# A change to a kernel

A Trainium2 kernel in raw Bass. Each change is traced through the code before it is run; then its result is given, and at the end why.

## The inputs

From the reference program:

~~~python
D_MODEL = 2048
BATCH = 1
SEQ = 256
DEPTH = 1
NSA_HEADS = 16
NSA_KV_HEADS = 4
NSA_Q_PER_KV = NSA_HEADS // NSA_KV_HEADS
NSA_HEAD_DIM = 128
CMP_BLOCK = 32
CMP_STRIDE = 16
SLC_BLOCK = 64
SLC_TOP = 16
WINDOW = 512
Q_BLOCK = 128
ROPE_THETA = 500000.0
ROPE_DIM = NSA_HEAD_DIM // 4
SSM_D_INNER = D_MODEL
SSM_HEAD_DIM = 64
SSM_HEADS = SSM_D_INNER // SSM_HEAD_DIM
SSM_GROUPS = 4
SSM_HEADS_PER_GROUP = SSM_HEADS // SSM_GROUPS
SSM_STATE = 128
SSM_CONV = 4
SSM_CHUNK = 128
SSM_CONV_CH = SSM_D_INNER + 2 * SSM_GROUPS * SSM_STATE
PEER_HEADS = 8
PEER_N_KEYS = 128
PEER_N_EXPERTS = PEER_N_KEYS * PEER_N_KEYS
PEER_D_KEY = 256
PEER_TOPK = 16
TOKEN_BLOCK = 128
Q_COLS = NSA_HEADS * NSA_HEAD_DIM
KV_COLS = 3 * 2 * NSA_KV_HEADS * NSA_HEAD_DIM
NSA_GATE_COLS = 3 * NSA_HEADS
Z_COLS = SSM_D_INNER
XBC_COLS = SSM_CONV_CH
DT_COLS = SSM_HEADS
MERGE_COLS = 2 * D_MODEL
IN_SIZES = (Q_COLS, KV_COLS, NSA_GATE_COLS, Z_COLS, XBC_COLS, DT_COLS, MERGE_COLS)
EPS = 1e-6
~~~

The reference program's inputs, by name, type and shape:

~~~text
x: float32 [1, 256, 2048]
attn_norm: float32 [1, 2048]
w_in: float32 [1, 2048, 14416]
gate_bias: float32 [1, 2, 2048]
nsa_cmp_pos: float32 [1, 2, 32, 128]
nsa_cmp_w1: float32 [1, 2, 4096, 128]
nsa_cmp_b1: float32 [1, 2, 128]
nsa_cmp_w2: float32 [1, 2, 128, 128]
ssm_conv_w: float32 [1, 4, 3072]
ssm_conv_b: float32 [1, 3072]
ssm_dt_bias: float32 [1, 32]
ssm_a_log: float32 [1, 32]
ssm_d: float32 [1, 32]
ssm_norm: float32 [1, 2048]
w_branch_nsa: float32 [1, 2048, 2048]
w_branch_ssm: float32 [1, 2048, 2048]
w_out: float32 [1, 2048, 2048]
ffn_norm: float32 [1, 2048]
peer_w_q: float32 [1, 2048, 2048]
peer_sub_keys: float32 [1, 8, 2, 128, 128]
peer_u: float32 [1, 16384, 2048]
peer_v: float32 [1, 16384, 2048]
final_norm: float32 [2048]
~~~

## The kernel

This version passes the check below. Parts that the changes do not touch are left out, as marked.

~~~python
from contextlib import ExitStack
import numpy as np
import concourse.bass as bass
from concourse import mybir
from concourse.alu_op_type import AluOpType as ALU
ACT = mybir.ActivationFunctionType
AX = mybir.AxisListType
F32 = mybir.dt.float32
F32R = mybir.dt.float32r
U32 = mybir.dt.uint32
ds = bass.ds
P = 128
D = 2048
KT = D // P
S = 256
# ... lines 16 to 18 left out
PIECE = 1024
HKT = KT // 2
HEADS, GROUPS, RPG, HD = 16, 4, 4, 128
SCALE = HD ** -0.5
CB, CS = 32, 16
NC = S // CS - CB // CS + 1
ROPE = HD // 4
THETA = 500000.0
SH, SG, SHG, SP_, SN, CHUNK = 32, 4, 8, 64, 128, 128
CONV = 4
XT_T, XBC_T, Z_T, MG_T = 16, 24, 16, 32
PH, TOPK, NKEY = 8, 16, 128
# ... lines 31 to 34 left out
T_A, T_B = 0, QKV_A
T_ATT = T_B + QKV_B
T_SSD = T_ATT + ATT_T
T_BN = T_SSD + SSD_T
T_BS, T_WO, T_WQ = T_BN + KT, T_BN + 2 * KT, T_BN + 3 * KT
# ... lines 40 to 45 stand in the diff
A_Q, A_VT, A_GD, A_K, A_VTOK, A_XBC, A_Z, A_MG = (k * KB for k in (0, 16, 24, 32, 48, 56, 80, 96))
A_END = 128 * KB
C_IDENT, C_IOTA, C_ONES, C_TRI = 0, P, 2 * P, 3 * P
C_KEEP = 4 * P
C_ROT, C_COS, C_SIN, C_MASK, C_CB, C_C01 = 0, P, P + S, P + 2 * S, P + 3 * S, P + 3 * S + 2 * NC
C_PHASE = P + 3 * S + 4 * NC
V_AN, V_SN, V_GB, V_CW, V_FN, V_ON, V_CB, V_B1, V_DS, V_POS, V_DTB, V_AL = (
    0, 16, 32, 64, 160, 176, 192, 216, 218, 234, 298, 330)
V_END = 362
def shape_constants():
    keep = np.zeros((P, C_KEEP), np.float32)
# ... lines 57 to 61 left out
    phase = np.zeros((P, C_PHASE), np.float32)
    half = ROPE // 2
    for d in range(half):
        phase[d + half, C_ROT + d] = -1
        phase[d, C_ROT + d + half] = 1
    inv = np.float32(THETA) ** (-np.arange(half, dtype=np.float32) / np.float32(half))
# ... lines 68 to 77 left out
class Tile:
    def __init__(self, i, k, c):
        self.i, self.k, self.c = i, k, c
    def times(self, m, a=0):
        return self.i * (self.k * m) + (self.c * m + a)
    def half(self, a=0):
        return self.i * (self.k // 2) + (self.c // 2 + a)
    def __add__(self, n):
        return Tile(self.i, self.k, self.c + n)
def wait(eng, sem, value):
    if not isinstance(value, int) or value > 0:
        eng.wait_ge(sem, value)
class Steps:
    def __init__(self, eng, sem):
        self.eng, self.sem, self.base, self.n, self.at = eng, sem, 0, 0, 0
    def mark(self, ins):
        self.n += 1
        ins.then_inc(self.sem, 1)
    def wait(self):
        self.eng.wait_ge(self.sem, self.base + self.n)
    def __call__(self, ins):
        self.mark(ins)
        self.wait()
    def apart(self, ins):
        self(ins)
        self.eng.nop(nofuse=True)
    def turns(self, first, end, per, body):
        start = self.n
        with self.eng.Fori(first, end) as i:
            self.base, self.n = i * per + (start - first * per), 0
            body(i)
            assert self.n == per, (self.n, per)
        self.base, self.n = 0, start + (end - first) * per
def build(nc, a, stop=99):
    with ExitStack() as ctx:
        def sb(name, shape, dt=F32, stack=ctx):
            return stack.enter_context(nc.sbuf_tensor(name, shape, dt))
        def sem(name):
            return ctx.enter_context(nc.semaphore(name))
        with ExitStack() as early:
            act1_hi = sb("act1_hi", [P, KT * S], F32R, early)
            act1_lo = sb("act1_lo", [P, KT * S], F32R, early)
        arena = sb("arena", [P, A_END])
# ... lines 121 to 127 stand in the diff
        raw = sb("raw", [P, 4 * PIECE])
        w_hi = sb("w_hi", [P, 4 * PIECE], F32R)
# ... lines 130 to 135 stand in the diff
        def ar(at, n):
# ... lines 137 to 144 stand in the diff
        cos_t, sin_t = ar(phase_at + C_COS, S), ar(phase_at + C_SIN, S)
        mask_t = ar(phase_at + C_MASK, S)
        cmp_bias = ar(phase_at + C_CB, 2 * NC)
        cmp_01 = ar(phase_at + C_C01, 2 * NC)
        raw_landed = [sem(f"raw_landed{k}") for k in range(4)]
        hi_ready, lo_ready = sem("hi_ready"), sem("lo_ready")
        piece_used, tile_evicted = sem("piece_used"), sem("tile_evicted")
        v_step, a_step, p_step = sem("v_step"), sem("a_step"), sem("p_step")
        par_in, x_in, w1_in, phase_in = sem("par_in"), sem("x_in"), sem("w1_in"), sem("phase_in")
        E = {}
        def ev(name):
            if name not in E:
                E[name] = sem(name)
            return E[name]
        for name in ("sq_ready", "sum_ready", "var_ready", "root_ready", "h_ready", "h_hi", "h_split",
# ... lines 160 to 166 left out
                     "seg_ready", "seg_exp", "m_ready", "c_exp", "c_ready", "state", "state_kept", "y_sum",
                     "y_used", "g_ready", "gsq_ready", "gsum", "gsum_kept",
                     "gvar", "groot", "gn_ready", "gn_hi", "g_split",
                     "gate_ready", "merged", "merged_hi", "merged_lo", "res_in", "x2_ready", "x2g_hi", "x2g_lo",
# ... lines 171 to 178 stand in the diff
        @block.sync
        def _(sp):
            def load(src, n_before, q, i, k, m):
                slot = m % 4
                wait(sp, lo_ready, i * k + (n_before + m - 3))
                sp.dma_start(piece_ap(raw, slot), src[ds(i * k + m, 1)].rearrange("a p n -> (a p) n"))\
                  .then_inc(raw_landed[slot], 16)
            before = 0
            for name, n in (("w_in", 2 * T_BN), ("w_mix", 8 * KT), ("u", 2 * NKEY), ("v", 2 * NKEY)):
# ... lines 188 to 192 left out
                with sp.Fori(first, n // 4) as i:
                    for m in range(4):
                        load(a[name], before, None, i, 4, m)
                before += n
# ... lines 197 to 206 stand in the diff
                slot = (T.c % 2) * 2 + h
                hi, lo = piece_ap(w_hi, slot), piece_ap(w_lo, slot % 2)
                pe.wait_ge(hi_ready, T.times(2, h + 1))
                for n, (w, x) in enumerate(((hi, hi_rhs), (hi, lo_rhs), (lo, hi_rhs))):
                    if n == 2:
                        pe.wait_ge(lo_ready, T.times(2, h + 1))
                    for k in range(HKT):
                        kt = h * HKT + k
                        mm = pe.matmul(out, w[:, k * P:(k + 1) * P], x[:, kt * S:(kt + 1) * S],
                                       start=(h == 0 and n == 0 and k == 0), stop=(h == 1 and n == 2 and k == HKT - 1))
                mm.then_inc(piece_used, 1)
            def tile(T, hi_rhs, lo_rhs):
                wait(pe, tile_evicted, T.times(1, -1))
                for h in range(2):
                    half_tile(T, h, bank[T.c % 2][:, 0:S], hi_rhs, lo_rhs)
            def stage(T0, n, hi_rhs, lo_rhs):
                first = 0
                if T0 == 0:
                    tile(Tile(0, 2, 0), hi_rhs, lo_rhs)
                    tile(Tile(0, 2, 1), hi_rhs, lo_rhs)
                    first = 1
                with pe.Fori(first, n // 2) as i:
                    for m in range(2):
                        tile(Tile(i, 2, T0 + m), hi_rhs, lo_rhs)
# ... lines 231 to 245 left out
            for n in range(4):
                for g in range(GROUPS):
                    b, tt = n // 2, n % 2
                    mm = pe.transpose(bank[2 + n][:, g * P:(g + 1) * P],
                                      ar(A_VT + (b * GROUPS + g) * S + tt * P, P), ident)
                mm.then_inc(ev("v_turned"), 1)
            for n in range(4):
                src = ar(A_GD + (n // 2) * S + (n % 2) * P, P)
                mm = pe.transpose(bank[6][:, n * P:(n + 1) * P], src, ident)
            mm.then_inc(ev("g_turned"), 1)
            for c in range(2):
# ... lines 257 to 263 left out
                for l in range(CB):
                    mm = pe.matmul(bank[1][:, 0:1], w1[:, l * P:(l + 1) * P],
                                   par[:, V_POS + c * CB + l:V_POS + c * CB + l + 1],
                                   start=(l == 0), stop=(l == CB - 1))
                mm.then_inc(ev("hid_sum"), 1)
# ... lines 269 to 273 left out
            for g in range(GROUPS):
                mm = pe.matmul(bank[6][0:NC, g * P:(g + 1) * P], hid[1][:, g * NC:(g + 1) * NC], w2[:, P:2 * P],
                               start=True, stop=True)
            mm.then_inc(ev("cmp_out"), 1)
# ... lines 278 to 282 left out
            def attention_turn(i, first):
# ... lines 284 to 290 left out
                def scores(hh):
# ... lines 292 to 298 left out
                    for tt in range(TT):
                        mm = pe.matmul(bank[2][:, tt * NC:(tt + 1) * NC], q[:, tt * P:(tt + 1) * P],
                                       kc_group(i), start=True, stop=True)
                    mm.then_inc(ev("scores"), 1)
                def turn_p(hh):
# ... lines 304 to 313 left out
                    for tt in range(TT):
                        mm = pe.transpose(bank[6][0:NC, S + tt * P:S + (tt + 1) * P],
                                          pr[:, 3 * S + tt * NC:3 * S + (tt + 1) * NC], ident)
                    mm.then_inc(ev("p_turned"), 1)
# ... lines 318 to 364 left out
            def ssd_turn(i, first):
# ... lines 366 to 369 left out
                for c in range(2):
                    for t in range(4):
                        mm = pe.transpose(bank[2 + c][:, t * P:(t + 1) * P],
                                          xs_stage[:, t * S + c * P:t * S + (c + 1) * P], ident)
                mm.then_inc(ev("x_turned"), 1)
                pe.transpose(bank[6][:, 0:P], b_stage[:, 0:P], ident)
                for c in range(2):
                    mm = pe.matmul(bank[6][:, (1 + c) * P:(2 + c) * P], b_stage[:, c * P:(c + 1) * P],
                                   c_stage[:, c * P:(c + 1) * P], start=True, stop=True)
                mm.then_inc(ev("b_turned"), 1)
                tile(T, act0_hi, act0_lo)
                for c in range(2):
# ... lines 382 to 384 left out
                    for n in range(2):
                        mm = pe.matmul(bank[4 + n][:, :], ones, ebuf[c][:, n * 512:(n + 1) * 512],
                                       start=True, stop=True)
                    mm.then_inc(ev("acsb"), 1)
# ... lines 389 to 398 left out
                for t in range(4):
                    b, at = bank[2 + t // 2], (t % 2) * S
                    for r in (2 * t, 2 * t + 1):
                        rows = slice((r % 2) * SP_, (r % 2 + 1) * SP_)
# ... lines 403 to 407 left out
                        mm = pe.matmul(b[rows, at + P:at + S], xde[:, head], cs_buf[:, r * P:(r + 1) * P],
                                       start=False, stop=True)
                mm.then_inc(ev("y_sum"), 1)
                tile(T + 4, act0_hi, act0_lo)
                pe.wait_ge(ev("gsq_ready"), i + 1)
                for t in range(4):
                    mm = pe.matmul(bank[7][:, 0:S], ones, cs_buf[:, t * S:(t + 1) * S], start=(t == 0), stop=(t == 3))
                mm.then_inc(ev("gsum"), 1)
# ... lines 416 to 429 left out
            stage(T_WQ, KT, act0_hi, act0_lo)
            if stop < 5:
                return
            pe.wait_ge(tile_evicted, T_U)
            pe.wait_ge(ev("subk_in"), 16)
            qp, subk = ar(A_MG + 16 * KB, KT * S), ar(A_MG, 8 * KB)
            for n in range(8):
                if n >= 4:
                    pe.wait_ge(ev("s_kept"), n - 3)
                for m in range(4):
                    tt, hc = n // 4, (n % 4) * 4 + m
                    mm = pe.matmul(bank[4 + n % 4][:, m * P:(m + 1) * P], qp[:, hc * S + tt * P:hc * S + (tt + 1) * P],
                                   subk[:, hc * P:(hc + 1) * P], start=True, stop=True)
                mm.then_inc(ev("s_sum"), 1)
            stage(T_U, U1_T, act0_hi, act0_lo)
            pe.wait_ge(ev("gate_done"), 1)
            res = ar(A_Z - 3 * KB, 3 * S)
            for n in range(3):
                for tt in range(TT):
# ... lines 449 to 505 stand in the diff
        def _(act):
            st = Steps(act, a_step)
            act.dma_start(ar(A_MG, KT * S).rearrange("p (k t) -> p k t", k=KT), a["x"].rearrange("k p t -> p k t"))\
               .then_inc(x_in, 16)
            def hi(T, h):
                slot = (T.c % 2) * 2 + h
                act.wait_ge(raw_landed[slot], T.half(1) * 16)
                wait(act, piece_used, T.times(2, h - 3))
                act.activation(piece_ap(w_hi, slot), piece_ap(raw, slot), ACT.Copy).then_inc(hi_ready, 1)
            def pair(T):
                hi(T, 0)
                hi(T, 1)
            def stage(T0, n, evict, late=None, per=2):
                def turn(i, first):
                    for m in range(per):
                        pair(Tile(i, per, T0 + m))
                        if not (first and m == 0):
                            evict(Tile(i, per, m - 1))
                turn(0, True)
                with act.Fori(1, n // per) as i:
                    turn(i, False)
                evict(Tile(0, per, n - 1))
            def nothing(T):
                pass
            def keep_in(at, T0):
                def evict(T):
                    act.wait_ge(piece_used, T.times(2, 2 * T0 + 2))
# ... lines 533 to 537 left out
            act.activation(ar(0, KT * S), ar(A_MG, KT * S), ACT.Square).then_inc(st.sem, 1)
# ... lines 539 to 550 left out
            for tt in range(TT):
                src = bank[6][:, tt * P:tt * P + 3 * HEADS].rearrange("p (h b) -> p h b", b=3)
                act.activation(gsig[:, :, 2 * tt:2 * tt + 2], src[:, :, 1:3], ACT.Sigmoid).then_inc(ev("g_kept"), 1)
                ins = act.activation(gsig[:, :, 4 + tt:5 + tt], src[:, :, 0:1], ACT.Sigmoid)
                st.mark(ins)
            st.wait()
# ... lines 557 to 569 left out
            def attention_turn(i, first):
# ... lines 571 to 581 left out
                def keep_pt(hh):
# ... lines 583 to 585 left out
                    act.activation(ar(A_MG + 16 * KB, 2 * S), bank[5][:, :], ACT.Copy).then_inc(ev("p_kept_a"), 1)
# ... lines 587 to 609 left out
            act.activation(tmp[:, 128:160], par[:, V_AL:V_AL + 32], ACT.Exp).then_inc(ev("dt_exp"), 1)
            act.wait_ge(ev("acs_kept"), 1)
            act.wait_ge(ev("dte_in"), 1)
            act.activation(small[:, 328:360], small[:, 328:360], ACT.Exp).then_inc(ev("dte_ready"), 1)
# ... lines 614 to 627 left out
            def ssd_turn(i, first):
# ... lines 629 to 636 left out
                act.activation(btok, bank[6][:, 0:P], ACT.Copy).then_inc(ev("b_kept"), 1)
# ... lines 638 to 654 left out
                act.activation(xde, bank[7][:, :], ACT.Copy).then_inc(ev("state_kept"), 1)
# ... lines 656 to 659 left out
                act.activation(cs_buf, arena[:, ds(A_Z + i * 4 * S, 4 * S)], ACT.Square).then_inc(ev("gsq_ready"), 1)
# ... lines 661 to 669 left out
            def gate0(T):
                act.activation(arena[:, ds(T.times(S, A_MG), S)], arena[:, ds(T.times(S, A_MG), S)], ACT.Sigmoid,
                               bias=par[:, ds(T.times(1, V_GB), 1)]).then_inc(ev("gate_ready"), 1)
            def gate1(T):
                act.activation(arena[:, ds(T.times(S, A_MG + KT * S), S)], arena[:, ds(T.times(S, A_MG + KT * S), S)],
                               ACT.Sigmoid, bias=par[:, ds(T.times(1, V_GB + KT), 1)]).then_inc(ev("gate_ready"), 1)
# ... lines 676 to 686 left out
            def wo(T):
                act.wait_ge(ev("x2_ready"), T.times(1, 1))
                act.activation(act0_hi[:, ds(T.times(S), S)], arena[:, ds(T.times(S, A_MG), S)], ACT.Copy)\
                   .then_inc(ev("x2g_hi"), 1)
            stage(T_WO, KT, wo)
            act.wait_ge(ev("x2var"), 1)
            act.activation(ar(A_XBC + 18 * KB, S), ar(A_XBC + 17 * KB, S), ACT.Sqrt).then_inc(ev("x2root"), 1)
            stage(T_WQ, KT, nothing)
# ... lines 695 to 697 left out
            for n in range(1, 8, 2):
# ... lines 699 to 701 left out
                act.activation(s_all[:, n * 512:(n + 1) * 512], bank[4 + n % 4][:, :], ACT.Copy).then_inc(ev("s_kept"), 1)
            def gelu(T0):
                def evict(T):
                    act.wait_ge(ev("dots_scaled"), T.times(1, T0 + 1))
                    act.activation(arena[:, ds(T.times(S, T0 * S), S)], arena[:, ds(T.times(S, T0 * S), S)], ACT.Gelu)\
                       .then_inc(ev("g_done"), 1)
                return evict
            stage(T_U, U1_T, gelu(0))
# ... lines 710 to 732 stand in the diff
        def _(v):
            st = Steps(v, v_step)
            def lo(T, h):
                slot = (T.c % 2) * 2 + h
                v.wait_ge(hi_ready, T.times(2, h + 1))
                wait(v, piece_used, T.times(2, h - 1))
                v.tensor_tensor(piece_ap(w_lo, slot % 2), piece_ap(raw, slot), piece_ap(w_hi, slot).bitcast(F32),
                                ALU.subtract).then_inc(lo_ready, 1)
            def pair(T):
                lo(T, 0)
                lo(T, 1)
            def stage(T0, n, evict=None, steps=0, late=None, per=2):
                def turn(i, first):
                    for m in range(per):
                        pair(Tile(i, per, T0 + m))
                        if late and not (first and m < 2):
                            late(Tile(i, per, m - 2))
                        if evict and not (first and m == 0):
                            evict(Tile(i, per, m - 1))
                turn(0, True)
                st.turns(1, n // per, per * steps, lambda i: turn(i, False))
                if late:
                    late(Tile(0, per, n - 2))
                if evict:
                    evict(Tile(0, per, n - 1))
                if late:
                    late(Tile(0, per, n - 1))
            def rstd(total, n, var, root, t1, out, var_ev, root_ev):
                v.tensor_scalar(var, total, 1.0 / n, EPS, ALU.mult, ALU.add).then_inc(var_ev, 1)
# ... lines 762 to 775 left out
            for c in range(4):
                buf = ar(A_MG + (16 + 4 * (c % 2)) * KB, PIECE)
                for k in range(4):
                    kt = 4 * c + k
                    ins = v.scalar_tensor_tensor(buf[:, k * S:(k + 1) * S], ar(A_MG + kt * S, S),
                                                 par[:, V_AN + kt:V_AN + kt + 1], r1, ALU.mult, ALU.mult)
                    st.mark(ins)
                st.wait()
                v.nop().then_inc(ev("h_ready"), 1)
# ... lines 785 to 796 left out
            for n in range(6):
# ... lines 798 to 802 left out
                v.nop().then_inc(ev("krope"), 1)
# ... lines 804 to 812 left out
            for c in range(2):
                v.wait_ge(ev("hid_sum"), c + 1)
                st(v.tensor_tensor(small[:, 360 + c:361 + c], bank[1][:, 0:1], par[:, V_B1 + c:V_B1 + c + 1], ALU.add))
                v.tensor_scalar(ar(A_MG + 27 * KB + c * 64, GROUPS * NC), bank[0][:, 0:GROUPS * NC],
                                small[:, 360 + c:361 + c], None, ALU.add).then_inc(ev("hid_used"), 1)
# ... lines 818 to 821 left out
            def attention_turn(i, first):
# ... lines 823 to 828 left out
                def rope(hh):
# ... lines 830 to 834 left out
                    v.tensor_tensor(q, q, t, ALU.add).then_inc(ev("q_roped"), 1)
                    v.wait_ge(ev("q_roped"), n_of(hh) + 1)
                def score(hh):
# ... lines 838 to 854 left out
                    st.wait()
                def probs(hh):
# ... lines 857 to 867 left out
                    v.nop().then_inc(ev("probs"), 1)
# ... lines 869 to 924 left out
            v.tensor_tensor(dte, bank[2][:, 64:96], acs[:, 0:32], ALU.subtract).then_inc(ev("dte_in"), 1)
# ... lines 926 to 928 left out
            def conv_turn(i, first):
                for m in range(2):
# ... lines 931 to 936 left out
                    for n in range(1, CONV):
                        ins = v.scalar_tensor_tensor(
# ... lines 939 to 942 left out
                        else:
                            ins.then_inc(ev("conv_done"), 1)
# ... lines 945 to 959 left out
            def ssd_turn(i, first):
# ... lines 961 to 976 left out
                v.nop().then_inc(ev("xdt_ready"), 1)
# ... lines 978 to 982 left out
                def seg(c):
                    v.wait_ge(ev("acsb"), i * 2 + (c + 1))
                    for n in range(2):
                        ins = v.tensor_tensor(
# ... lines 987 to 991 left out
                    st.wait()
# ... lines 993 to 1014 left out
                st.wait()
# ... lines 1016 to 1019 left out
                v.tensor_copy(arena[:, ds(A_XBC + i * 4 * S, S)], bank[7][:, 0:S]).then_inc(ev("gsum_kept"), 1)
# ... lines 1021 to 1031 left out
            def bn(T):
                v.wait_ge(ev("gate_ready"), T.times(1, 1))
                v.wait_ge(piece_used, T.times(2, 2 * T_BN + 2))
                m0 = arena[:, ds(T.times(S, A_MG), S)]
                v.tensor_tensor(m0, m0, bank[T.c % 2][:, 0:S], ALU.mult).then_inc(tile_evicted, 1)
            v.wait_ge(piece_used, 2 * T_BN)
            for c in range(4):
# ... lines 1039 to 1043 left out
                st.wait()
                v.nop().then_inc(ev("gn_ready"), 1)
# ... lines 1046 to 1051 left out
            def bs(T):
                v.wait_ge(ev("gate_ready"), T.times(1, KT + 1))
                v.wait_ge(piece_used, T.times(2, 2 * T_BS + 2))
# ... lines 1055 to 1058 left out
                v.tensor_tensor(m0, m0, m1, ALU.add).then_inc(ev("merged"), 1)
# ... lines 1060 to 1065 left out
            def wo(T):
                v.wait_ge(piece_used, T.times(2, 2 * T_WO + 2))
# ... lines 1068 to 1083 left out
            def wq(T):
                v.wait_ge(piece_used, T.times(2, 2 * T_WQ + 2))
# ... lines 1086 to 1109 left out
            rows = lambda x: x.unsqueeze(2).broadcast_to([P, 16, 16])
            cols = lambda x: x.unsqueeze(1).broadcast_to([P, 16, 16])
            FLOOR = -3.0e38
            def dots(T0):
                def evict(T):
                    v.wait_ge(piece_used, T.times(2, 2 * (T_U + T0) + 2))
                    v.tensor_tensor(arena[:, ds(T.times(S, T0 * S), S)], bank[T.c % 2][:, 0:S], r2, ALU.mult)\
                     .then_inc(tile_evicted, 1)
                    v.wait_ge(tile_evicted, T.times(1, T_U + T0 + 1))
                    v.nop().then_inc(ev("dots_scaled"), 1)
                return evict
            def top_parts(i):
                def keys():
# ... lines 1123 to 1131 left out
                    st.wait()
# ... lines 1133 to 1145 left out
                def index(n, place):
                    st(v.tensor_tensor(mat(eq), rows(place), cols(iota[:, 0:16]), ALU.is_equal))
                    st(v.tensor_tensor(mat(eq), mat(eq), cols(sif[:, n * 16:(n + 1) * 16]), ALU.mult))
                    st(v.tensor_reduce(arena[:, ds(res_at + n * S + i * 16, 16)], mat(eq), AX.X, ALU.add))
                return (keys, pairs, lambda: index(0, paf), lambda: index(1, pbf))
            scale1 = dots(0)
            def top_turn(i, first):
                parts = top_parts(i)
                for m in range(4):
                    pair(Tile(i, 4, T_U + m))
                    if not (first and m == 0):
                        scale1(Tile(i, 4, m - 1))
                    parts[m]()
            top_turn(0, True)
            st.turns(1, U1_T // 4, 12 + 11 + 6, lambda i: top_turn(i, False))
            scale1(Tile(0, 4, U1_T - 1))
            g3 = ar(res_at + 2 * S, S).rearrange("p (h k) -> p h k", k=16)
            mx = small[:, 352:368]
            st(v.tensor_copy(mx.unsqueeze(2), g3[:, :, 0:1]))
            v.tensor_tensor(g3, g3, mx.unsqueeze(2).broadcast_to([P, 16, 16]), ALU.subtract).then_inc(ev("gate_in"), 1)
            v.wait_ge(ev("gate_exp"), 1)
            st(v.tensor_reduce(mx, g3, AX.X, ALU.add))
            st(v.reciprocal(mx, mx))
            v.tensor_tensor(g3, g3, mx.unsqueeze(2).broadcast_to([P, 16, 16]), ALU.mult).then_inc(ev("gate_done"), 1)
# ... lines 1170 to 1224 stand in the diff
                 ev("fvar"), ev("froot"))
# ... lines 1226 to 1233 stand in the diff
            pool.dma_start(const, a["const"]).then_inc(par_in, 16)
            pool.dma_start(par, a["par"]).then_inc(par_in, 16)
            pool.dma_start(ar(phase_at, C_PHASE), a["phase"]).then_inc(phase_in, 16)
            pool.dma_start(ar(A_XBC, 2 * CB * P + 2 * P), a["cmp_w"]).then_inc(w1_in, 16)
# ... lines 1238 to 1244 left out
            def stage_v(i, first):
# ... lines 1246 to 1253 left out
                pool.tensor_copy(ar(A_MG + 25 * KB, P)[0:NC, :], arena[0:NC, ds(A_K + 12 * KB + i * P, P)]).then_inc(ev("v_staged"), 1)
# ... lines 1255 to 1261 left out
            def stage_x(i, first):
                if not first:
                    pool.wait_ge(ev("g_ready"), i)
                pool.tensor_copy(ar(A_K, 4 * S), arena[:, ds(A_XBC + i * 4 * S, 4 * S)]).then_inc(p_step, 1)
                pool.tensor_copy(ar(A_K + 4 * KB, S), arena[:, ds(A_XBC + 16 * S + i * S, S)]).then_inc(p_step, 1)
                pool.tensor_copy(ar(A_K + 5 * KB, S), arena[:, ds(A_XBC + 20 * S + i * S, S)]).then_inc(p_step, 1)
                pool.wait_ge(p_step, i * 3 + (GROUPS + 3))
                pool.nop().then_inc(ev("x_staged"), 1)
# ... lines 1270 to 1280 left out
            with pool.Fori(0, KT) as i:
                pool.wait_ge(ev("x2_ready"), i + 1)
                x2 = arena[:, ds(A_Z + i * S, S)]
# ... lines 1284 to 1286 left out
                pool.tensor_tensor(acc, acc, sq, ALU.add).then_inc(p_step, 1)
                pool.wait_ge(p_step, i * 2 + (n0 + 2))
                pool.nop().then_inc(ev("sumsq"), 1)
            pool.dma_start(a["spill"], ar(A_Z, KT * S)).then_inc(ev("spilled"), 16)
            pool.wait_ge(ev("x2g_lo"), KT)
            pool.dma_start(ar(A_MG, 8 * KB), a["subk"]).then_inc(ev("subk_in"), 16)
            pool.wait_ge(ev("spilled"), 16)
            if stop < 6:
# ... lines 1295 to 1319 stand in the diff
def padded(w):
    return np.concatenate([w, np.zeros((w.shape[0], P - w.shape[1]), w.dtype)], axis=1)
def columns(x):
    return x.reshape(-1, P).T
def lay_out(x, attn_norm, w_in, gate_bias, nsa_cmp_pos, nsa_cmp_w1, nsa_cmp_b1, nsa_cmp_w2, ssm_conv_w, ssm_conv_b,
            ssm_dt_bias, ssm_a_log, ssm_d, ssm_norm, w_branch_nsa, w_branch_ssm, w_out, ffn_norm, peer_w_q,
            peer_sub_keys, peer_u, peer_v, final_norm):
    w = w_in[0]
    at = np.cumsum([0, HEADS * HD, 6 * GROUPS * HD, 3 * HEADS, D, XBC_T * P, SH, 2 * D])
    q, kv, gate, z, xbc, dt, merge = (w[:, at[n]:at[n + 1]] for n in range(7))
    branch = lambda b, c: kv[:, (b * 2 + c) * GROUPS * HD:(b * 2 + c + 1) * GROUPS * HD]
    w_in_t = np.concatenate([q, branch(1, 1), branch(2, 1), padded(gate), padded(dt),
# ... lines 1332 to 1338 stand in the diff
        cw.transpose(2, 1, 0).reshape(P, XBC_T * CONV), columns(ffn_norm[0]), columns(final_norm),
        columns(ssm_conv_b[0]), nsa_cmp_b1[0].T, columns(np.repeat(ssm_d[0], SP_)),
        nsa_cmp_pos[0].transpose(2, 0, 1).reshape(P, 2 * CB),
        np.tile(ssm_dt_bias[0], (P, 1)), np.tile(ssm_a_log[0], (P, 1))], axis=1)
    assert par.shape[1] == V_END
    cmp_w = np.concatenate([nsa_cmp_w1[0].reshape(2, CB, P, P).transpose(2, 0, 1, 3).reshape(P, 2 * CB * P),
                            nsa_cmp_w2[0].transpose(1, 0, 2).reshape(P, 2 * P)], axis=1)
    return {
        "x": x[0].T.reshape(KT, P, S),
# ... lines 1348 to 1354 stand in the diff
def kernel(**inputs):
    import concourse.bacc as bacc
    from concourse.bass_utils import run_bass_kernel_spmd
    nc = bacc.Bacc("TRN2", target_bir_lowering=False, num_devices=1)
# ... lines 1359 to 1364 left out
    return np.ascontiguousarray(r.results[0]["out"].reshape(D, S).T)[None]
~~~

## The check

Each version is built for the chip and then run in the instruction-level simulator with its race detector on. The run must end, and the outputs must be finite and agree with the reference within bounds. A version can fail by a data race, a semaphore race, a deadlock, NaN or inf, wrong values, a read of memory that it has not written, or a refusal by the build. The simulator fills memory that was never written with NaN and refuses most reads of bytes that still belong to an earlier tile. The race detector takes semaphore waits and drains, with what follows from them, as order. Queue order serves between TensorE's matmuls and transposes, except in the row-tile case below; on another engine it does not order a compute instruction's write after an earlier compute instruction's read, whatever the distance. It also counts as data races, when nothing orders them, two engines on one PSUM bank and 32-partition quadrant, reads included; two matmuls from different row tiles of one tiling mode into one bank and quadrant; and two Pool instructions in which different Q7 cores both read or both write the same 16 partitions, the cores being counted from each operand's start partition. A wait on an engine's compute instruction covers its earlier compute instructions. Most reads of SBUF or PSUM bytes last written under another tensor's name are refused, padding included.

## Change 1, to the kernel above

~~~diff
--- before.py
+++ after.py
@@ -40,6 +40,13 @@
 T_U = T_BN + 4 * KT
 U1_T = 64
 T_U2 = T_U + U1_T
+WT = 8
+JH = NKEY // 2
+W_STEPS = S // WT
+W_TILES, W_AT = 14, (0, 2, 4, 6, 7, 9, 11, 12)
+U3_T = NKEY - U1_T - W_TILES * W_STEPS // len(W_AT)
+T_U3 = T_U + NKEY - U3_T
+SWEEP = NKEY // 2 // 8
 T_V = T_U + NKEY
 P_V = 2 * T_V
 KB = 256
@@ -121,7 +128,7 @@
         with ExitStack() as early:
             act0_hi = sb("act0_hi", [P, KT * S], F32R, early)
             act0_lo = sb("act0_lo", [P, KT * S], F32R, early)
-        onehot = sb("onehot", [P, 8 * KB])
+        onehot_late = sb("onehot_late", [P, 8 * KB])
         av_hi = sb("av_hi", [P, 4 * S], F32R)
         av_lo = sb("av_lo", [P, 4 * S], F32R)
         x3 = sb("x3", [P, KT * S])
@@ -130,6 +137,7 @@
         w_lo = sb("w_lo", [P, 2 * PIECE], F32R)
         kept = sb("kept", [P, C_KEEP + V_END])
         const, par = kept[:, 0:C_KEEP], kept[:, C_KEEP:C_KEEP + V_END]
+        zeros = par[:, V_CB:V_CB + P]
         r2 = kept[:, C_TRI:C_TRI + S]
         small = sb("small", [P, 872])
         bank = [ctx.enter_context(nc.psum_tensor(f"bank{i}", [P, 512], F32)) for i in range(8)]
@@ -137,8 +145,13 @@
             return arena[:, at:at + n]
         def slot_major(n):
             return small[:, n * S:(n + 1) * S]
-        def gate_cols(n, i, b):
-            return small[:, ds(i * 8 + (n * S + 4 * b), 4)].unsqueeze(2).broadcast_to([P, 4, P])
+        onehot_early = arena[:, A_END - 8 * KB:A_END]
+        def oh_rows(store):
+            return store[:, 0:WT * P]
+        def oh_cols(store, n):
+            return store[:, WT * P + n * WT * JH:WT * P + (n + 1) * WT * JH]
+        def gate_cols(n, step):
+            return small[:, ds(step.times(WT, n * S), WT)].unsqueeze(2).broadcast_to([P, WT, JH])
         ident, iota, ones, tri = (const[:, k:k + P] for k in (C_IDENT, C_IOTA, C_ONES, C_TRI))
         phase_at = A_MG + 28 * KB
         rot = ar(phase_at + C_ROT, P)
@@ -171,8 +184,10 @@
                      "sumsq", "x2sum", "x2var", "x2root", "rstd2", "spilled", "subk_in", "s_sum", "s_kept",
                      "top_done", "gate_in", "gate_exp", "gate_done", "i_turned", "i_kept",
                      "dots_scaled", "g_done", "rows_ready", "ohi", "gj", "w_sum", "w_used", "v_zero", "av_hi_r", "av_lo_r", "back_in",
-                     "sweep", "sweep_used", "fsq", "fsum", "fvar", "froot", "out_ready", "stored"):
+                     "sweep", "sweep_used", "last_kept", "fsq", "fsum", "fvar", "froot", "out_ready", "stored"):
             ev(name)
+        def expert_col(s, i, m):
+            return arena[:, ds(i * 8 * S + (m - 8 * SWEEP * (s - s // 2)) * S, S)]
         block = ctx.enter_context(nc.Block())
         def piece_ap(ring, slot):
             return ring[:, slot * PIECE:(slot + 1) * PIECE]
@@ -197,10 +212,12 @@
                 if (name == "w_in" and stop < 4) or (name == "w_mix" and stop < 5) or (name == "u" and stop < 7):
                     break
             if stop >= 7:
-                sp.wait_ge(ev("out_ready"), 1)
-                sp.dma_start(a["out"].rearrange("k p t -> p k t"),
-                             x3[:, :].rearrange("p (k t) -> p k t", k=KT)).then_inc(ev("stored"), 16)
-                sp.wait_ge(ev("stored"), 16)
+                for c in range(4):
+                    sp.wait_ge(ev("out_ready"), c + 1)
+                    sp.dma_start(a["out"][4 * c:4 * c + 4].rearrange("k p t -> p k t"),
+                                 x3[:, c * PIECE:(c + 1) * PIECE].rearrange("p (k t) -> p k t", k=4))\
+                      .then_inc(ev("stored"), 16)
+                sp.wait_ge(ev("stored"), 64)
         @block.tensor
         def _(pe):
             def half_tile(T, h, out, hi_rhs, lo_rhs):
@@ -449,57 +466,63 @@
                     mm = pe.transpose(bank[2 + n][:, tt * P:(tt + 1) * P],
                                       res[:, n * S + tt * P:n * S + (tt + 1) * P], ident)
                 mm.then_inc(ev("i_turned"), 1)
-            stage(T_U2, NKEY - U1_T, act0_hi, act0_lo)
-            if stop < 6:
-                return
             pe.wait_ge(ev("i_kept"), 3)
-            def w_turn(i, first):
-                for b in range(2):
-                    if not first:
-                        pe.wait_ge(ev("w_used"), i * 2 + (b - 1))
-                    pe.wait_ge(ev("ohi"), i * 8 + 4 * (b + 1))
-                    pe.wait_ge(ev("gj"), i * 2 + (b + 1))
-                    for t in range(4):
-                        at = (b * 4 + t) * P
-                        mm = pe.matmul(bank[2 + b][:, t * P:(t + 1) * P], onehot[:, at:at + P],
-                                       onehot[:, 8 * P + at:9 * P + at], start=True, stop=True)
-                    mm.then_inc(ev("w_sum"), 1)
-            w_turn(0, True)
-            with pe.Fori(1, S // 8) as i:
-                w_turn(i, False)
+            def w_step(step, store, first=False):
+                n = step.c % 2
+                if not first:
+                    pe.wait_ge(ev("w_used"), step.times(1, -1))
+                pe.wait_ge(ev("ohi"), step.times(WT, WT))
+                pe.wait_ge(ev("gj"), step.times(1, 1))
+                rows, cols = oh_rows(store), oh_cols(store, n)
+                for t in range(WT):
+                    mm = pe.matmul(bank[2 + n][:, t * JH:(t + 1) * JH], rows[:, t * P:(t + 1) * P],
+                                   cols[:, t * JH:(t + 1) * JH], start=True, stop=True)
+                mm.then_inc(ev("w_sum"), 1)
+            def u2_turn(i, first):
+                for m in range(W_TILES):
+                    tile(Tile(i, W_TILES, T_U2 + m), act0_hi, act0_lo)
+                    if m in W_AT:
+                        n = W_AT.index(m)
+                        w_step(Tile(i, 8, n), onehot_early, first and n < 2)
+            u2_turn(0, True)
+            with pe.Fori(1, W_STEPS // 8) as i:
+                u2_turn(i, False)
+            stage(T_U3, U3_T, act0_hi, act0_lo)
             if stop < 7:
                 return
             pe.wait_ge(ev("v_zero"), 1)
-            def v_piece(p, m):
-                hi, lo = piece_ap(w_hi, m), piece_ap(w_lo, m % 2)
-                ah, al = av_hi[:, m * S:(m + 1) * S], av_lo[:, m * S:(m + 1) * S]
-                pe.wait_ge(hi_ready, p + (P_V + 1))
-                pe.wait_ge(ev("av_hi_r"), p + 1)
+            def v_piece(i, m):
+                slot = m % 4
+                hi, lo = piece_ap(w_hi, slot), piece_ap(w_lo, slot % 2)
+                ah, al = av_hi[:, slot * S:(slot + 1) * S], av_lo[:, slot * S:(slot + 1) * S]
+                pe.wait_ge(hi_ready, i * 8 + (P_V + m + 1))
+                pe.wait_ge(ev("av_hi_r"), i * 8 + (m + 1))
                 for n, (w, x) in enumerate(((hi, ah), (hi, al), (lo, ah))):
                     if n == 1:
-                        pe.wait_ge(ev("av_lo_r"), p + 1)
+                        pe.wait_ge(ev("av_lo_r"), i * 8 + (m + 1))
                     if n == 2:
-                        pe.wait_ge(lo_ready, p + (P_V + 1))
+                        pe.wait_ge(lo_ready, i * 8 + (P_V + m + 1))
                     for k in range(HKT):
                         mm = pe.matmul(bank[4 + k // 2][:, (k % 2) * S:(k % 2 + 1) * S], w[:, k * P:(k + 1) * P], x,
                                        start=False, stop=False, skip_group_check=True)
                 mm.then_inc(piece_used, 1)
-            zeros = onehot[:, 0:P]
-            for s in range(2):
-                if s == 1:
-                    pe.wait_ge(ev("sweep_used"), 1)
+            def rim(start):
                 for b in range(4):
-                    pe.matmul(bank[4 + b][:, :], zeros, onehot[:, 0:512], start=True, stop=False,
-                              skip_group_check=True)
-                with pe.Fori(s * 32, (s + 1) * 32) as i:
-                    for m in range(4):
-                        v_piece(i * 4 + m, m)
-                for b in range(4):
-                    mm = pe.matmul(bank[4 + b][:, :], zeros, onehot[:, 0:512], start=False, stop=True,
+                    mm = pe.matmul(bank[4 + b][:, :], zeros, const[:, 0:512], start=start, stop=not start,
                                    skip_group_check=True)
-                mm.then_inc(ev("sweep"), 1)
-            pe.wait_ge(ev("fsq"), 1)
+                return mm
+            for s in range(4):
+                if s > 0:
+                    pe.wait_ge(ev("sweep_used"), s)
+                rim(True)
+                with pe.Fori(s * SWEEP, (s + 1) * SWEEP) as i:
+                    for m in range(8):
+                        v_piece(i, m)
+                        if s < 2 and m % 4 == 1:
+                            w_step(Tile(i, 2, W_STEPS + m // 4), onehot_late)
+                rim(False).then_inc(ev("sweep"), 1)
             for k in range(KT):
+                pe.wait_ge(ev("fsq"), k // 2 + 1)
                 mm = pe.matmul(bank[2][:, 0:S], ones, ar(k * S, S), start=(k == 0), stop=(k == KT - 1))
             mm.then_inc(ev("fsum"), 1)
         @block.scalar
@@ -710,23 +733,37 @@
             act.wait_ge(ev("gate_in"), 1)
             gates = ar(A_Z - 3 * KB + 2 * S, S)
             act.activation(gates, gates, ACT.Exp).then_inc(ev("gate_exp"), 1)
-            stage(T_U2, NKEY - U1_T, gelu(U1_T))
+            u2_gelu = gelu(U1_T)
+            def u2_turn(i, first):
+                for m in range(W_TILES):
+                    pair(Tile(i, W_TILES, T_U2 + m))
+                    if not (first and m == 0):
+                        u2_gelu(Tile(i, W_TILES, m - 1))
+            u2_turn(0, True)
+            with act.Fori(1, W_STEPS // 8) as i:
+                u2_turn(i, False)
+            u2_gelu(Tile(0, 2, NKEY - U1_T - U3_T - 1))
+            stage(T_U3, U3_T, gelu(NKEY - U3_T))
             if stop < 7:
                 return
-            def v_pieces(i, first):
-                for m in range(4):
-                    act.wait_ge(raw_landed[m], (i + (P_V // 4 + 1)) * 16)
-                    act.wait_ge(piece_used, i * 4 + (P_V + m - 3))
-                    act.activation(piece_ap(w_hi, m), piece_ap(raw, m), ACT.Copy).then_inc(hi_ready, 1)
-                    j = arena[:, ds((i if first else i - 32) * 4 * S + m * S, S)]
-                    act.activation(av_hi[:, m * S:(m + 1) * S], j, ACT.Copy).then_inc(ev("av_hi_r"), 1)
-            act.wait_ge(ev("w_used"), S // 4)
-            with act.Fori(0, 32) as i:
-                v_pieces(i, True)
-            with act.Fori(32, 64) as i:
-                v_pieces(i, False)
-            act.wait_ge(ev("sweep_used"), 2)
-            act.activation(ar(0, KT * S), x3[:, :], ACT.Square).then_inc(ev("fsq"), 1)
+            act.wait_ge(ev("w_used"), W_STEPS)
+            act.wait_ge(piece_used, P_V)
+            for s in range(4):
+                if s == 2:
+                    act.wait_ge(ev("w_used"), 2 * W_STEPS)
+                with act.Fori(s * SWEEP, (s + 1) * SWEEP) as i:
+                    for m in range(8):
+                        slot = m % 4
+                        act.wait_ge(raw_landed[slot], i * 32 + (P_V // 4 + m // 4 + 1) * 16)
+                        act.wait_ge(piece_used, i * 8 + (P_V + m - 3))
+                        act.activation(piece_ap(w_hi, slot), piece_ap(raw, slot), ACT.Copy).then_inc(hi_ready, 1)
+                        act.activation(av_hi[:, slot * S:(slot + 1) * S], expert_col(s, i, m), ACT.Copy)\
+                           .then_inc(ev("av_hi_r"), 1)
+            act.wait_ge(ev("sweep_used"), 3)
+            for b in range(8):
+                if b >= 4:
+                    act.wait_ge(ev("last_kept"), b - 3)
+                act.activation(ar(b * 512, 512), x3[:, b * 512:(b + 1) * 512], ACT.Square).then_inc(ev("fsq"), 1)
             act.wait_ge(ev("fvar"), 1)
             act.activation(ar(A_XBC + S, S), ar(A_XBC, S), ACT.Sqrt).then_inc(ev("froot"), 1)
         @block.vector
@@ -1170,55 +1207,69 @@
             for n in range(3):
                 v.wait_ge(ev("i_turned"), n + 1)
                 v.tensor_copy(slot_major(n), bank[2 + n][:, 0:S]).then_inc(ev("i_kept"), 1)
-            stage(T_U2, NKEY - U1_T, dots(U1_T))
-            if stop < 6:
+            v.memset(zeros, 0.0).then_inc(ev("v_zero"), 1)
+            v.wait_ge(ev("g_done"), U1_T)
+            a_tj = ar(0, NKEY * S).rearrange("p (j t) -> p t j", t=S)
+            tok = lambda x: x.rearrange("p (t j) -> p t j", t=WT)
+            def gated_cols(step, half, store, first=False):
+                out = tok(oh_cols(store, step.c % 2))
+                if not first:
+                    v.wait_ge(ev("w_sum"), step.times(1, half * W_STEPS - 1))
+                st(v.tensor_tensor(out, iota[:, half * JH:(half + 1) * JH].unsqueeze(1).broadcast_to([P, WT, JH]),
+                                   gate_cols(1, step), ALU.is_equal))
+                v.tensor_tensor(out, out, gate_cols(2, step), ALU.mult).then_inc(ev("gj"), 1)
+            def gate_acts(step, half):
+                v.wait_ge(ev("w_sum"), step.times(1, half * W_STEPS + 1))
+                av = a_tj[:, ds(step.times(WT), WT), half * JH:(half + 1) * JH]
+                v.tensor_tensor(av, av, tok(bank[2 + step.c % 2][:, :]), ALU.mult).then_inc(ev("w_used"), 1)
+            u2_dots = dots(U1_T)
+            def u2_turn(i, first):
+                for m in range(W_TILES):
+                    pair(Tile(i, W_TILES, T_U2 + m))
+                    if not (first and m == 0):
+                        u2_dots(Tile(i, W_TILES, m - 1))
+                    if m in W_AT:
+                        n = W_AT.index(m)
+                        gated_cols(Tile(i, 8, n), 0, onehot_early, first and n < 2)
+                    if m - 1 in W_AT:
+                        gate_acts(Tile(i, 8, W_AT.index(m - 1)), 0)
+            u2_turn(0, True)
+            st.turns(1, W_STEPS // 8, 8, lambda i: u2_turn(i, False))
+            u2_dots(Tile(0, 2, NKEY - U1_T - U3_T - 1))
+            stage(T_U3, U3_T, dots(NKEY - U3_T))
+            if stop < 7:
                 return
             v.wait_ge(ev("g_done"), NKEY)
-            v.wait_ge(piece_used, 2 * T_V)
-            a_tj = ar(0, NKEY * S).rearrange("p (j t) -> p t j", t=S)
-            tok = lambda x: x.rearrange("p (t j) -> p t j", t=4)
-            def w_turn(i, first):
-                for b in range(2):
-                    out = tok(onehot[:, (8 + 4 * b) * P:(12 + 4 * b) * P])
-                    if not first:
-                        v.wait_ge(ev("w_sum"), i * 2 + (b - 1))
-                    st(v.tensor_tensor(out, iota.unsqueeze(1).broadcast_to([P, 4, P]), gate_cols(1, i, b),
-                                       ALU.is_equal))
-                    v.tensor_tensor(out, out, gate_cols(2, i, b), ALU.mult).then_inc(ev("gj"), 1)
-                for b in range(2):
-                    v.wait_ge(ev("w_sum"), i * 2 + (b + 1))
-                    av = a_tj[:, ds(i * 8 + 4 * b, 4), :]
-                    v.tensor_tensor(av, av, tok(bank[2 + b][:, :]), ALU.mult).then_inc(ev("w_used"), 1)
-            w_turn(0, True)
-            st.turns(1, S // 8, 2, lambda i: w_turn(i, False))
-            if stop < 7:
-                return
-            v.wait_ge(ev("w_sum"), S // 4)
-            v.memset(onehot[:, 0:512], 0.0).then_inc(ev("v_zero"), 1)
-            def v_pieces(i, first):
-                for m in range(4):
-                    v.wait_ge(hi_ready, i * 4 + (P_V + m + 1))
-                    v.wait_ge(piece_used, i * 4 + (P_V + m - 1))
-                    v.tensor_tensor(piece_ap(w_lo, m % 2), piece_ap(raw, m), piece_ap(w_hi, m).bitcast(F32),
+            v.wait_ge(piece_used, P_V)
+            def v_turn(s, i):
+                for m in range(8):
+                    slot = m % 4
+                    v.wait_ge(hi_ready, i * 8 + (P_V + m + 1))
+                    v.wait_ge(piece_used, i * 8 + (P_V + m - 1))
+                    v.tensor_tensor(piece_ap(w_lo, slot % 2), piece_ap(raw, slot), piece_ap(w_hi, slot).bitcast(F32),
                                     ALU.subtract).then_inc(lo_ready, 1)
-                    v.wait_ge(ev("av_hi_r"), i * 4 + (m + 1))
-                    j = arena[:, ds((i if first else i - 32) * 4 * S + m * S, S)]
-                    v.tensor_tensor(av_lo[:, m * S:(m + 1) * S], j, av_hi[:, m * S:(m + 1) * S].bitcast(F32),
-                                    ALU.subtract).then_inc(ev("av_lo_r"), 1)
-            def keep_sweep(s):
+                    v.wait_ge(ev("av_hi_r"), i * 8 + (m + 1))
+                    v.tensor_tensor(av_lo[:, slot * S:(slot + 1) * S], expert_col(s, i, m),
+                                    av_hi[:, slot * S:(slot + 1) * S].bitcast(F32), ALU.subtract)\
+                     .then_inc(ev("av_lo_r"), 1)
+                    if s < 2 and m % 4 == 0:
+                        gated_cols(Tile(i, 2, m // 4), 1, onehot_late)
+                    if s < 2 and m % 4 == 3:
+                        gate_acts(Tile(i, 2, m // 4), 1)
+            for s in range(4):
+                st.turns(s * SWEEP, (s + 1) * SWEEP, 2 if s < 2 else 0, lambda i: v_turn(s, i))
+                v.wait_ge(ev("back_in"), 16)
                 v.wait_ge(ev("sweep"), s + 1)
                 for b in range(4):
-                    x = x3[:, (s * 8 + 2 * b) * S:(s * 8 + 2 * b + 2) * S]
-                    st.mark(v.tensor_tensor(x, x, bank[4 + b][:, :], ALU.add))
-                st.wait()
-                v.nop().then_inc(ev("sweep_used"), 1)
-            with v.Fori(0, 32) as i:
-                v_pieces(i, True)
-            v.wait_ge(ev("back_in"), 16)
-            keep_sweep(0)
-            with v.Fori(32, 64) as i:
-                v_pieces(i, False)
-            keep_sweep(1)
+                    x = x3[:, ((s % 2) * 8 + 2 * b) * S:((s % 2) * 8 + 2 * b + 2) * S]
+                    ins = v.tensor_tensor(x, x, bank[4 + b][:, :], ALU.add)
+                    if s < 3:
+                        st.mark(ins)
+                    else:
+                        ins.then_inc(ev("last_kept"), 1)
+                if s < 3:
+                    st.wait()
+                    v.nop().then_inc(ev("sweep_used"), 1)
             v.wait_ge(ev("fsum"), 1)
             r3 = ar(A_XBC + 2 * S, S)
             rstd(bank[2][:, 0:S], D, ar(A_XBC, S), ar(A_XBC + S, S), ar(A_XBC + 3 * S, S), r3,
@@ -1226,8 +1277,9 @@
             for k in range(KT):
                 x = x3[:, k * S:(k + 1) * S]
                 st.mark(v.scalar_tensor_tensor(x, x, par[:, V_ON + k:V_ON + k + 1], r3, ALU.mult, ALU.mult))
-            st.wait()
-            v.nop().then_inc(ev("out_ready"), 1)
+                if k % 4 == 3:
+                    st.wait()
+                    v.nop().then_inc(ev("out_ready"), 1)
         @block.gpsimd
         def _(pool):
             st = Steps(pool, p_step)
@@ -1295,25 +1347,25 @@
                 pool.wait_ge(ev("subk_in"), 16)
                 return
             pool.wait_ge(ev("i_kept"), 3)
-            pool.wait_ge(piece_used, 2 * T_V)
-            def w_turn(i, first):
-                for b in range(2):
-                    if not first:
-                        pool.wait_ge(ev("w_sum"), i * 2 + (b - 1))
-                    rows = small[:, 784 + 4 * b:788 + 4 * b]
-                    pool.tensor_copy(rows, small[:, ds(i * 8 + 4 * b, 4)]).then_inc(ev("rows_ready"), 1)
-                    pool.wait_ge(ev("rows_ready"), i * 2 + (b + 1))
-                    pool.nop(nofuse=True)
-                    for t in range(4):
-                        pool.tensor_scalar(onehot[:, (4 * b + t) * P:(4 * b + t + 1) * P], iota, rows[:, t:t + 1],
-                                           None, ALU.is_equal).then_inc(ev("ohi"), 1)
-            w_turn(0, True)
-            with pool.Fori(1, S // 8) as i:
-                w_turn(i, False)
+            def onehot_rows(step, half, store, first=False):
+                if not first:
+                    pool.wait_ge(ev("w_sum"), step.times(1, half * W_STEPS))
+                rows = small[:, 784:784 + WT]
+                pool.tensor_copy(rows, small[:, ds(step.times(WT), WT)]).then_inc(ev("rows_ready"), 1)
+                pool.wait_ge(ev("rows_ready"), step.times(1, half * W_STEPS + 1))
+                pool.nop(nofuse=True)
+                for t in range(WT):
+                    pool.tensor_scalar(oh_rows(store)[:, t * P:(t + 1) * P], iota, rows[:, t:t + 1],
+                                       None, ALU.is_equal).then_inc(ev("ohi"), 1)
+            onehot_rows(Tile(0, 1, 0), 0, onehot_early, True)
+            with pool.Fori(1, W_STEPS) as i:
+                onehot_rows(Tile(i, 1, 0), 0, onehot_early)
             if stop < 7:
                 return
-            pool.wait_ge(piece_used, 2 * T_V)
+            pool.wait_ge(piece_used, P_V)
             pool.dma_start(x3[:, :], a["spill"]).then_inc(ev("back_in"), 16)
+            with pool.Fori(0, W_STEPS) as i:
+                onehot_rows(Tile(i, 1, 0), 1, onehot_late)
 def col_tiles(w):
     n = w.shape[1] // P
     return w.reshape(2, HKT, P, n, P).transpose(3, 0, 2, 1, 4).reshape(2 * n, P, PIECE)
@@ -1332,7 +1384,7 @@
                              branch(1, 0), branch(2, 0), branch(0, 0), branch(0, 1), xbc, z, merge], axis=1)
     keep, phase = shape_constants()
     u = peer_u[0].reshape(NKEY, NKEY, 2, HKT, P)
-    v = peer_v[0].reshape(NKEY, NKEY, 2, PIECE)
+    v = peer_v[0].reshape(NKEY, 2, JH, 2, PIECE)
     cw = ssm_conv_w[0].reshape(CONV, XBC_T, P)
     par = np.concatenate([
         columns(attn_norm[0]), columns(ssm_norm[0]), columns(gate_bias[0]),
@@ -1348,7 +1400,7 @@
         "w_in": col_tiles(w_in_t),
         "w_mix": np.concatenate([col_tiles(m[0]) for m in (w_branch_nsa, w_branch_ssm, w_out, peer_w_q)]),
         "u": u.transpose(1, 2, 4, 3, 0).reshape(2 * NKEY, P, PIECE),
-        "v": v.transpose(2, 1, 0, 3).reshape(2 * NKEY, P, PIECE),
+        "v": v.transpose(1, 3, 2, 0, 4).reshape(2 * NKEY, P, PIECE),
         "subk": peer_sub_keys[0].transpose(3, 0, 1, 2).reshape(P, 2 * PH * NKEY),
         "cmp_w": cmp_w, "par": par, "const": keep, "phase": phase,
     }
~~~

### Trace

1. The diff in order.
- Constants: WT=8, JH=64, W_STEPS=32, W_TILES=14. U3_T=128-64-14*32//8=8, T_U3=T_U+120, SWEEP=8.
- Buffers: `onehot` becomes `onehot_late`. `onehot_early` is arena columns 30720..32767. `zeros` is par 192..319. `oh_rows`, `oh_cols` and `expert_col` are new, as is semaphore `last_kept`; `gate_cols` is rewritten.
- SP: the output leaves in four chunks.
- PE: w steps (banks 2/3) are interleaved with U2 tiles (banks 0/1) and with v sweeps 0-1. There are four sweeps on banks 4-7, and `fsum` waits per tile.
- ACT: `u2_turn`, a U3 stage, four sweeps, and Square in eight parts.
- DVE: memset of `zeros`, `gated_cols`/`gate_acts`, four sweeps, chunked output.
- Pool: `onehot_rows` in two halves.
- Host: `v` is laid out as (j half, d half, j, i).

2. Do the indices agree? Sweep s covers pieces 64s..64s+63. `expert_col` gives j = 8i+m-64(s-s//2). Sweep 0 covers j 0..63, sweep 1 again 0..63, sweep 2 (i=16, m=0) gives 128-64=64, and the last is 255-128=127. The host order (s//2, s%2) matches, as does `x3` at `(s % 2) * 8`. Values agree.

3. Tile counts. U2 uses k=14: trips 0..3 cover tiles 64..119. The final `u2_gelu(Tile(0,2,55))` and `u2_dots` give tile 119, and U3 gives 120..127. `half` gives 7i+c//2, correct because 14 is even. Each trip has eight `gated_cols`, each with one `st`, matching `st.turns(..., 8, ...)`. Sweeps 0-1 have two, the others none. The asserts hold.

4. Is `onehot_early` overwritten too soon? It is arena tiles 120..127, with 1024 columns for rows and 2*512 for cols. The last use is w step 31, at i=3, m=12. Dots of tile 120 waits `piece_used` of that tile, which PE issues later, and MATMULs complete in program order. Its old contents (`qp`) were read by PE before `i_turned`, and Pool waits `i_kept` 3. Both ends are ordered.

5. W ring. PE step k waits `w_used` k-1, `ohi` 8k+8 and `gj` k+1. DVE waits `w_sum` k-1 before cols k%2, and Pool waits `w_sum` k before rows.
- k=0 and k=1 skip the waits harmlessly on DVE and PE.
- k=4 (m=7): DVE runs gated_cols(4) and then gate_acts(3). PE needs w_used 3, given by gate_acts(2) at m=5.
- k=31: gate_acts comes at m=13 of the last trip.
- Half 1, k=0: w_sum 31 on DVE, 32 on Pool; w_used 31 on PE.

No cycle among DVE, PE and Pool appears. ACT's gelu(m-1) waits only for dots(m-1), which DVE reaches after `pair(m)`.

6. Are the activations ready for gating? Half 0 touches tiles 0..63 after `v.wait_ge(ev("g_done"), U1_T)`. Half 1 touches 64..127 after `g_done` 128. ACT reads tiles 0..63 after `w_used` 32 and the others after 64. DVE's reads follow `av_hi_r`, so they inherit that order. Sweeps 0-1 read tiles disjoint from those half 1 rewrites.

7. `zeros`: memset of par 192..319. `V_ON` at 176..191 survives, and r2 (kept 384..639) does not meet kept 704..831. Earlier readers precede `gate_done`, hence `i_turned`. PE waits `v_zero`. `const[:, 0:512]` holds finite values, part of r2 among them, so the rim products are zero.

8. Which wait makes `small` visible to the first gated step? DVE writes it here: `v.tensor_copy(slot_major(n), bank[2 + n][:, 0:S]).then_inc(ev("i_kept"), 1)`. The first reader is `gated_cols(Tile(0,8,0), 0, onehot_early, True)`, whose `is_equal` reads `gate_cols(1, step)` = small 256..263. What does DVE wait for between the two?
- `i_turned` 3 is PE's transpose, before the third copy. PE does not wait for copy 1 before it.
- `g_done` 64 is ACT's gelu of tile 63, from its U1 stage.
- `pair` of tile T_U2 waits `hi_ready` 2*T_U2+1 and +2, and `piece_used` 2*T_U2-1 and 2*T_U2. Those pieces are all U1's, issued by PE before it reads `i_kept`.
- `hi_ready` rests on `raw_landed`. The load of piece q waited for `lo_ready` q-3, meaning the lo of piece q-4, an earlier DVE instruction than the copies.
- At first and m==0 there is no `u2_dots`, and the `w_sum` wait is skipped.

So no wait reaches `i_kept`. PE and Pool wait for `i_kept` 3, but neither hands anything back to DVE before this read.

9. Does the distance help? Between copy 1 and the read stand copy 2, the memset and two `lo` subtractions. The Trainium skill's VectorE page says DRAIN does not make a same-engine read-after-write safe, and that a semaphore or one intervening DVE op removed the stale reads measured. On the chip the values would probably be right. Between DVE instructions the check's detector takes only semaphore waits and drains, with what follows from them, as order, so this pair stays unordered. The multiply reading slot_major(2) comes after `st(...)`, whose wait covers the copies, so only the first `is_equal` is exposed. The removed block had `stage(T_U2, ..., dots(U1_T))` between, with its `tile_evicted` self-wait and later PE waits; that cover is gone for step 0.

10. Remaining places. `onehot_late`, `av_*` and `x3` are first written after `piece_used` P_V on DVE, ACT and Pool. PE's rim waits `sweep_used` s. For bank 2 at `fsum`, PE waits `fsq`, and ACT waited `w_used` 64. Square parts 0-3 need `sweep_used` 3 and parts 4-7 need `last_kept` b-3. The final scaling follows `fsum`, which covers the last adds. `rows` on Pool is rewritten only after `w_sum`, which follows `ohi`. These all close.

11. Weighing. Layout, counts and progress hold. The open place is the first `is_equal`, which reads `small` written by an unawaited DVE copy on every schedule. The forecast is a data race report at step 0 of U2. The doubt is whether the detector lets queue order serve a read after a write four instructions away.

Verdict before the run: it fails with a data race (chance of passing: 37 in 100).

### Result

The version failed with a data race.

~~~text
RaceCondition: Single-core race (core 0)
READ(small) without proper synchronization with prior op WRITE(small) which is DVE instruction #1734, but this READ is only synchronized with DVE instructions through #1732.
Prior Instruction I-11512 : DVE TensorCopy wait:S[i_turned]>=2 out=[dt.float32@small_set+256:[[872, 128], [1, 256]]] in=[dt.float32@bank3_set:[[512, 128], [1, 256]]]  update:S[i_kept]++1
Current Instruction I-11523 : DVE TensorTensor out=[dt.float32@arena_set+31744:[[32768, 128], [1, 512]]] in=[dt.float32@kept_set+128:[[874, 128], [0, 8], [1, 64]], dt.float32@small_set+256:[[872, 128], [1, 8], [0, 64]]] op=AluOpType.is_equal  update:S[v_step]++1
~~~

## Trying a fix

Steps 8 and 9 found this fault. Write #1734 is the copy of slot 1 to small+256; I-11523 is the first is_equal, ordered only through #1732. The repair makes DVE itself wait for i_kept 3 before U2, which also covers slot 2.

~~~diff
--- before.py
+++ after.py
@@ -1208,4 +1208,5 @@
                 v.wait_ge(ev("i_turned"), n + 1)
                 v.tensor_copy(slot_major(n), bank[2 + n][:, 0:S]).then_inc(ev("i_kept"), 1)
+            v.wait_ge(ev("i_kept"), 3)
             v.memset(zeros, 0.0).then_inc(ev("v_zero"), 1)
             v.wait_ge(ev("g_done"), U1_T)
~~~

All three copies increment i_kept, and their own waits need only i_turned from PE, so DVE can reach 3 without a new cycle. Every later read of small by DVE then follows the copies. The wait touches no step count. The remaining risk is a second fault that the early report hid, in the interleaved w steps, the sweeps or lines left out; steps 4 to 7 and 10 close the printed ones. Chance of passing: 84 in 100.

The patched version passed the check.

The run confirms that one DVE wait on `i_kept` closes the reported pair and that no second fault stops the check; the patched version was not run on a chip. The patch cures the fault and keeps the interleaved w steps. It also holds the memset of `zeros` behind the three copies, which the fault does not need: the wait could stand after the memset, anywhere before the first `gated_cols`. Nor must the count be 3: a wait for 2 orders the reported pair, and the `st(...)` wait in `gated_cols` already covers the copy of slot 2, as step 9 says.

## Why change 1 failed

The rule comes from the task's check: queue order on DVE does not order this read after the write. Before the change, `v.wait_ge(tile_evicted, ...)` in `stage(T_U2, ...)` covered the copies. On a chip harm is unlikely (not run): the Trainium skill's VectorE page measured stale same-engine reads only between consecutive operations, and one intervening operation removed them. That is a measurement and no guarantee.

The trace in hindsight. Step 8 decided it: it asked which wait makes `small` visible to the first `is_equal`, went through the DVE waits and found none that reaches `i_kept`. The result settles step 11's doubt: the detector does not let queue order serve this read after a write, even with four DVE instructions between. Step 9's view of the chip stays not run. The patched version bears out the closings of steps 4 to 7 and 10 in the simulator only. The trace named no second fault, and the run showed none.

To carry over. When a change moves the first reader of a DVE-written buffer ahead of a stage whose waits covered the write, list every wait left on DVE between the two; waits on `i_kept` by PE and Pool do not order DVE's own read unless DVE then waits, before the read, for something that they signal after their waits.
